# A change to a kernel

A Trainium2 kernel in raw Bass. Each change is traced through the code before it is run; then its result is given, and at the end why.

## The inputs

From the reference program:

~~~python
D_MODEL = 1024
BATCH = 1
SEQ = 512
DEPTH = 1
DEC_BATCH = 8
DEC_SEQ = 4
PAST_LEN = 2048
PAGE_SIZE = 128
HEAD_DIM = 64
ROT_DIM = HEAD_DIM // 4
ROPE_THETA = 500000.0
EPS = 1e-6
QB = 128
NEG = -1e30
A_HEADS = 8
A_PATTERNS = ((128, 1), (512, 4), (2048, 16))
A_BUF = 2048
B_HEADS = 8
B_KV = 2
B_REP = B_HEADS // B_KV
CMP_LEN = 32
CMP_STRIDE = 16
CMP_HIDDEN = 128
SEL_BLOCK = 64
SEL_TOPK = 16
WIN_B = 512
SEL_QB = 32
MEM_TOKENS = 256
MEM_HEADS = 4
MEM_HEAD_DIM = 128
D_FF = 2816
CONV_W = 3
A_WIDTH = A_HEADS * HEAD_DIM
B_WIDTH = B_HEADS * HEAD_DIM
IN_SIZES = (A_WIDTH, A_WIDTH, A_WIDTH, B_WIDTH, 6 * B_KV * HEAD_DIM, 3 * B_HEADS, 2 * D_MODEL)
IN_TOTAL = sum(IN_SIZES)
kernel_name = 'hybrid_dilated_nsa_memxattn_convffn_step'
~~~

The reference program's inputs, by name, type and shape:

~~~text
x_prompt: float32 [1, 512, 1024]
x_sample: float32 [8, 4, 1024]
cache_a_kv: float32 [1, 8, 2048, 2, 8, 64]
cache_b_kv: float32 [1, 160, 128, 4, 2, 64]
cache_b_win: float32 [1, 8, 512, 2, 2, 64]
cache_mem_kv: float32 [1, 8, 256, 2, 4, 128]
cache_ffn_conv: float32 [1, 8, 2, 5632]
page_table: int32 [8, 16]
mem_prompt: float32 [1, 256, 1024]
g_mix: float32 [1, 1024]
w_in: float32 [1, 1024, 4888]
g_qa: float32 [1, 64]
g_ka: float32 [1, 64]
g_qb: float32 [1, 64]
g_kb: float32 [1, 3, 64]
pe_cmp: float32 [1, 2, 32, 64]
w_cmp1: float32 [1, 2, 2048, 128]
w_cmp2: float32 [1, 2, 128, 64]
w_br_a: float32 [1, 512, 1024]
w_br_b: float32 [1, 512, 1024]
w_o: float32 [1, 1024, 1024]
g_xattn: float32 [1, 1024]
g_mem: float32 [1, 1024]
w_mq: float32 [1, 1024, 512]
w_mkv: float32 [1, 1024, 1024]
g_mq: float32 [1, 128]
g_mk: float32 [1, 128]
w_mo: float32 [1, 512, 1024]
g_ffn: float32 [1, 1024]
w_ffn_up: float32 [1, 1024, 5632]
w_conv: float32 [1, 3, 5632]
b_conv: float32 [1, 5632]
w_ffn_down: float32 [1, 2816, 1024]
~~~

## The kernel

This version passes the check below. Parts that the changes do not touch are left out, as marked.

~~~python
from contextlib import ExitStack
import numpy as np
import concourse.bass as bass
from concourse import mybir
F32 = mybir.dt.float32
I32 = mybir.dt.int32
ALU = mybir.AluOpType
ACT = mybir.ActivationFunctionType
AX_X = mybir.AxisListType.X
ds = bass.ds
P = 128
D = 1024
KD = D // P
T = 512
QT = T // P
NSEQ, S = 8, 4
SN = NSEQ * S
NT = T + SN
HALF = NT // 2
PAST, PAGE = 2048, 128
NPAGE = PAST // PAGE
HD = 64
EPS = 1e-6
NEG = -1e30
SCALE = HD ** -0.5
# ... lines 26 to 33 left out
NCMP_P, NCMP_S = 31, 127
# ... lines 35 to 41 left out
def rope_tables():
    pos = np.concatenate([np.arange(T), np.tile(PAST + np.arange(S), NSEQ)]).astype(np.float32)
# ... lines 44 to 46 left out
    for p in range(P):
        if p % HD < 16:
            cos[p], sin[p] = np.cos(ang[:, p % 8]), np.sin(ang[:, p % 8]) * (-1 if p % HD < 8 else 1)
# ... lines 50 to 54 left out
def constants():
# ... lines 56 to 59 left out
    c["head_ones"] = (q // HD == k // HD).astype(np.float32)
# ... lines 61 to 68 left out
    c["mask_cmp"] = np.where(seen, 0.0, NEG).astype(np.float32).reshape(QT, P, NCMP_P).transpose(1, 0, 2)
    c["cmp_live"] = np.ascontiguousarray((tok >= 31).astype(np.float32).reshape(QT, P).T)
# ... lines 71 to 85 left out
    cs = 16 * np.arange(NCMP_S)
# ... lines 87 to 90 left out
    c["earlier"] = np.broadcast_to((j[None, :] < j[:, None]).astype(np.float32).reshape(-1), (P, NBLK * NBLK)).astype(np.float32)
# ... lines 92 to 94 left out
    c["token_of_row"] = pick.transpose(1, 0, 2).reshape(SN, 2 * P)
# ... lines 96 to 99 left out
def tiles(w):
    k, n = w.shape
    return w.reshape(k // P, P, n // P, P).transpose(2, 1, 0, 3)
def by_partition(v):
    return v.reshape(-1, P).T
def lay_out(x_prompt, x_sample, cache_a_kv, cache_b_kv, cache_b_win, cache_mem_kv, cache_ffn_conv, page_table,
            mem_prompt, g_mix, w_in, g_qa, g_ka, g_qb, g_kb, pe_cmp, w_cmp1, w_cmp2, w_br_a, w_br_b, w_o, g_xattn,
            g_mem, w_mq, w_mkv, g_mq, g_mk, w_mo, g_ffn, w_ffn_up, w_conv, b_conv, w_ffn_down):
    a = dict(constants())
    feature = lambda x: x.reshape(-1, D).T.reshape(KD, P, -1).transpose(1, 0, 2)
    a["x"] = np.concatenate([feature(x_prompt), feature(x_sample)], 2)
    a["mem"] = feature(mem_prompt)
    w = w_in[0]
    at = np.cumsum([0, 512, 512, 512, 512, 768, 24, 2048])
    qa, ka, va, qb, kvb, gb, gm = (w[:, at[i]:at[i + 1]] for i in range(7))
    qb = qb.reshape(D, 2, 4, HD).transpose(0, 2, 1, 3).reshape(D, 512)
    gb = gb.reshape(D, 3, 2, 4).transpose(0, 1, 3, 2).reshape(D, 24)
    kv = [kvb[:, i * P:(i + 1) * P] for i in range(6)]
    a["w_proj"] = tiles(np.concatenate([qa, ka, qb, kv[0], kv[2], kv[4], kv[1]], 1))
    a["w_val"] = np.concatenate([va, kv[3], kv[5], gb], 1).reshape(KD, P, VCOL).transpose(1, 0, 2)
    a["w_memk"] = tiles(w_mkv[0][:, :512])
    a["w_memv"] = w_mkv[0][:, 512:].reshape(KD, P, 512).transpose(1, 0, 2)
# ... lines 122 to 126 left out
    a["w_cmp1"] = w_cmp1[0].reshape(2, 2, 8, 2 * HD, P).transpose(3, 0, 1, 2, 4)
    a["pe_cmp"] = pe_cmp[0].reshape(2, 2, 8, 2 * HD).transpose(3, 0, 2, 1)
    k2 = np.zeros((P, 2, P), np.float32)
    k2[:, 0, :HD] = k2[:, 1, HD:] = w_cmp2[0, 0]
    a["w_cmp2"] = np.concatenate([k2.reshape(P, 2 * P), w_cmp2[0, 1]], 1)
    gates = tiles(gm)
    br_a = tiles(w_br_a[0])
    br_b = tiles(w_br_b[0].reshape(2, 4, HD, D).transpose(1, 0, 2, 3).reshape(512, D))
# ... lines 135 to 149 left out
    cw = w_conv[0].reshape(3, 2 * KF, P).transpose(2, 1, 0)
    a["w_conv"] = np.concatenate([cw, b_conv[0].reshape(2 * KF, P).T[:, :, None]], 2)
    a["ffn_past"] = cache_ffn_conv[0].reshape(NSEQ, 2, 2 * KF, P).transpose(3, 2, 0, 1)
    ka_, va_ = cache_a_kv[0, :, :, 0], cache_a_kv[0, :, :, 1]
    a["past_ka"] = ka_[:, KEYS_A].reshape(NSEQ, NKEY_A, 4, P).transpose(0, 2, 3, 1)
# ... lines 155 to 161 stand in the diff
    a["past_vw"] = cache_b_win[0, :, :, 1].reshape(NSEQ, 4, P, P).transpose(0, 2, 1, 3).reshape(NSEQ, P, 512)
    a["past_km"] = cache_mem_kv[0, :, :, 0].transpose(0, 3, 2, 1)
    a["past_vm"] = cache_mem_kv[0, :, :, 1].reshape(NSEQ, 2, P, 512).transpose(0, 2, 1, 3)
    a["page_table"] = page_table.reshape(1, -1).astype(np.int32)
# ... lines 166 to 171 left out
def lay_back(o):
    y = o["o_y"].transpose(2, 1, 0).reshape(NT, D)
    z = o["o_z"].transpose(2, 1, 0)
    va = np.concatenate([o["o_va"].transpose(1, 0, 2).reshape(T, 512), o["o_vas"]])
    vb = np.concatenate([o["o_vb"].transpose(1, 0, 2).reshape(T, 256), o["o_vbs"]])
    ka = z[:, KA:KA + 4].reshape(NT, 8, HD)
    new_a = np.stack([ka, va.reshape(NT, 8, HD)], 1)
    head = lambda v: v.reshape(NT, 2, HD)
# ... lines 180 to 182 left out
    mv = o["o_mv"].transpose(1, 0, 2).reshape(MTOK, MH, MHD)
    conv = o["o_conv"].transpose(2, 1, 0).reshape(18, 2 * FF)
    smp = lambda v: v[T:].reshape((1, NSEQ, S) + v.shape[1:])
    pro = lambda v: v[:T].reshape((1, 1, T) + v.shape[1:])
    out = (y[:T].reshape(1, T, D), y[T:].reshape(NSEQ, S, D), pro(new_a), pro(new_b), pro(new_w),
           np.stack([mk, mv], 1)[None, None], conv[:2].reshape(1, 1, 2, 2 * FF),
           smp(new_a), smp(new_b), smp(new_w), conv[2:].reshape(1, NSEQ, 2, 2 * FF))
# ... lines 190 to 192 left out
        self.engine, self.sem, self.n, self.offset = engine, sem, 0, None
    def done(self, instruction):
        instruction.then_inc(self.sem, 1)
        self.n += 1
        return self.n
    def wait(self, n=None):
        n = self.n if n is None else n
        self.engine.wait_ge(self.sem, n if self.offset is None else self.offset + n)
def halves(ap):
    return ap.rearrange("p (a b) -> p a b", a=2)
def reciprocal_root(dve, act, who, v, y, t, v_ready, y_ready, n, steps=None):
# ... lines 204 to 208 left out
    else:
        dve.wait_ge(y_ready, 2 * n + 2)
        steps.done(dve.scalar_tensor_tensor(out=t, in0=v, scalar=-0.5, in1=y, op0=ALU.mult, op1=ALU.mult))
# ... lines 212 to 214 left out
        steps.done(dve.scalar_tensor_tensor(out=y, in0=t, scalar=1.5, in1=y, op0=ALU.add, op1=ALU.mult))
        steps.wait()
def project(nc, d, m, sem):
    at, ps = m.at, m.ps
# ... lines 219 to 261 left out
    stored = sem("proj_stored")
    m.h_ready, m.z_full, m.z_out, m.tile_done = h_ready, z_full, z_out, tile_done
    m.val_full, m.val_out, m.sample_out, m.gate_ready, m.stored = val_full, val_out, sample_out, gate_ready, stored
# ... lines 265 to 285 left out
    def store_tiles(sp):
        sp.wait_ge(tile_done, NJOB)
        sp.dma_start(d["o_z"], m.z[:, :, :]).then_inc(stored, 16)
        sp.dma_start(d["o_mk"], m.mk[:, :, :]).then_inc(stored, 16)
    def store_values(sp):
        sp.wait_ge(val_out, NVAL)
        sp.wait_ge(sample_out, 1)
        sp.dma_start(d["o_va"], m.va[:, 0:QT, :]).then_inc(stored, 16)
        sp.dma_start(d["o_vas"], m.va[0:SN, QT, :]).then_inc(stored, 16)
        sp.dma_start(d["o_vb"], m.vb[:, 0:QT, :]).then_inc(stored, 16)
        sp.dma_start(d["o_vbs"], m.vb[0:SN, QT, :]).then_inc(stored, 16)
        sp.dma_start(d["o_mv"], m.mv[:, :, :]).then_inc(stored, 16)
    m.store_tiles, m.store_values = store_tiles, store_values
    def on_pool(pool):
        for k in range(1, KD):
# ... lines 301 to 304 left out
            pool.tensor_tensor(mem_sum[:, :], a, hm[:, k, 0:MTOK], ALU.add).then_inc(mem_summed, 1)
# ... lines 306 to 370 left out
    def on_pe(pe):
# ... lines 372 to 393 left out
        def product(j):
# ... lines 395 to 462 left out
        for kind, n in WORK:
            product(n) if kind == "tile" else values(n)
            if (kind, n) == ("tile", 3):
                columns()
    def on_dve(dve):
        step = Steps(dve, dve_step)
        def mean_of(r):
# ... lines 470 to 474 left out
            if r in ("x", "mem"):
                dve.tensor_scalar(dst, src, 1.0 / D, EPS, ALU.mult, ALU.add).then_inc(v_ready, 1)
            elif r < NTILE:
                dve.scalar_tensor_tensor(out=dst, in0=src, scalar=1.0 / HD, in1=halves(eps_v[:, :]),
                                         op0=ALU.mult, op1=ALU.add).then_inc(v_ready, 1)
            else:
                dve.tensor_scalar(dst, src, 1.0 / MHD, EPS, ALU.mult, ALU.add).then_inc(v_ready, 1)
        def refined(r, out):
# ... lines 483 to 488 left out
            step.done(dve.scalar_tensor_tensor(out=out, in0=bend[:, n], scalar=1.5, in1=y,
                                               op0=ALU.add, op1=ALU.mult))
        def rope(j):
# ... lines 492 to 498 left out
            dve.tensor_tensor(m.z[:, t, :], m.z[:, t, :], shuffled[:, :], ALU.add).then_inc(roped, 1)
# ... lines 500 to 511 left out
        for k in range(1, KD):
# ... lines 513 to 516 left out
            dve.tensor_tensor(x_sum[:, :], a, x_squares[:, k % 4, :], ALU.add).then_inc(summed, 1)
# ... lines 518 to 558 left out
    def scale_h(dve, t):
        n = slice(t * P, min((t + 1) * P, NT))
        dve.tensor_tensor(h[:, :, n], h[:, :, n],
                          x_root[:, n].unsqueeze(1).broadcast_to([P, KD, n.stop - n.start]), ALU.mult)\
            .then_inc(m.h_scaled, 1)
    def finish_values(dve, step):
        for t in [QT] + list(range(QT)):
            n = SN if t == QT else P
            dve.wait_ge(val_out, SAMPLE + 1 if t == QT else VAL + t + 1)
            part = m.gate[0:n, t, :]
            step.done(dve.tensor_scalar(part, part, 1.0, None, ALU.add))
            step.wait()
            dve.reciprocal(part, part).then_inc(gate_ready, 1)
# ... lines 572 to 576 left out
def attend_prompt(nc, d, m, sem):
    at, ps = m.at, m.ps
# ... lines 579 to 582 left out
    pages, w1 = at(17016, 2, NPAGE, 256), at(25208, 2, 2, 8, P)
# ... lines 584 to 586 left out
    p_second, p_inner, p_bent, p_hid = (at(31064 + 128 * n, 2, 2, 32) for n in range(4))
    score, prob_t = at(31608, 4, 2, T), at(35704, 2, 2, T)
    kc, c_max, c_sum = at(37752, C), at(37784, QT, 8), at(37816, QT, 8)
# ... lines 590 to 597 stand in the diff
    begun, cleared = sem("prompt_begun"), sem("prompt_cleared")
    chunked_ready, bias_ready = sem("chunked_ready"), sem("bias_ready")
    s_full, s_dve, s_act = sem("s_full"), sem("s_dve"), sem("s_act")
# ... lines 601 to 607 stand in the diff
    dve_step, pool_step = sem("prompt_dve_step"), sem("prompt_pool_step")
    copied = sem("sample_copied")
    m.table_in, m.proj_full, m.proj_free, m.s_full, m.s_dve, m.s_act = table_in, proj_full, proj_free, s_full, s_dve, s_act
    m.pv_done, m.t_out, m.o_out, m.copied = pv_done, t_out, o_out, copied
    O_BANK, PROJ = 6, 7
    P_PROJ, P_SMALL, C_SCORES, C_TURN = 1, 5, 7, 10
# ... lines 614 to 626 stand in the diff
        if t < U:
            s_users.append(("unit", t))
        if t == P_SMALL:
# ... lines 630 to 632 left out
        s_users += [("small", s) for s in range(NSEQ) if seq_step(s) + 3 == t]
# ... lines 634 to 647 left out
    def keys_of(i):
        j, kind, _ = units[i]
        return KA + j if kind == DIL else KS if kind == SLC else KW
# ... lines 651 to 664 stand in the diff
    m.turns_done, m.units = len(t_users), U
    def on_sync(sp):
        def load_pages(s):
            for p4 in range(NPAGE // 4):
                at = s * NPAGE + 4 * p4
                _, found = nc.values_load_multi_w_load_instructions(
                    table[0:1, at:at + 4], engines=(mybir.EngineType.SP,), min_val=0,
                    max_val=d["pages_cmp"].shape[0] - 1)
                for c, page in enumerate(found):
                    sp.dma_start(pages[:, s % 2, 4 * p4 + c, :],
                                 d["pages_cmp"][ds(page, 1)].rearrange("a p n -> p (a n)"))\
                        .then_inc(page_in[s % 2], 16)
# ... lines 677 to 681 left out
        sp.dma_start(w1, d["w_cmp1"]).then_inc(w_in, 16)
        sp.dma_start(w2, d["w_cmp2"]).then_inc(w_in, 16)
        sp.dma_start(mask_cmp, d["mask_cmp"]).then_inc(w_in, 16)
        sp.dma_start(live, d["cmp_live"]).then_inc(w_in, 16)
        sp.wait_ge(table_in, 16)
        sp.wait_ge(m.z_full, m.NJOB)
        load_pages(0)
        m.store_tiles(sp)
# ... lines 690 to 699 stand in the diff
        pool.memset(c_score[:, :, :, 31:32], 0.0).then_inc(cleared, 1)
        pool.memset(vc[:, :, :], 0.0).then_inc(cleared, 1)
        pool.wait_ge(m.val_out, m.NVAL)
# ... lines 703 to 707 left out
        step = Steps(pool, pool_step)
        def bend(a, b, n):
            pool.wait_ge(proj_free, n)
            step.done(pool.tensor_tensor(b, a, a, ALU.mult))
            step.wait()
            step.done(pool.tensor_scalar(b, b, CUBE, 1.0, ALU.mult, ALU.add))
            step.wait()
            pool.tensor_tensor(b, b, a, ALU.mult).then_inc(inner_ready, 1)
        for kv in range(2):
            bend(p_hid[:, kv, :, 0:C], p_inner[:, kv, :, 0:C], kv + 1)
        for s in range(NSEQ):
            for kv in range(2):
                bend(hid[:, s % 2, kv, :, 0:NCMP_S], inner[:, kv, :, 0:NCMP_S], 2 + 2 * s + kv + 1)
    def on_act(act):
        def exps(i):
            n = width(i)
            act.wait_ge(s_dve, s_done_count(("unit", i)))
            for e in range(2):
                last = act.activation(score[:, i % 4, e, 0:n], score[:, i % 4, e, 0:n], ACT.Exp,
                                      bias=low[:, i % 4, e:e + 1], scale=-1.0,
# ... lines 728 to 735 left out
        def prompt_second():
            act.wait_ge(bias_ready, 1)
            for kv in range(2):
                act.activation(p_second[:, kv], grouped(p_parts(kv)[1][:, 0:64]), ACT.Identity,
                               bias=m.cmp_bias[:, kv:kv + 1]).then_inc(second_ready, 1)
# ... lines 741 to 745 left out
        def prompt_small():
# ... lines 747 to 751 left out
            for r in range(4):
                rows, e = slice(32 * r, 32 * r + C), r % 2
                last = act.activation(vc[rows, r // 2, e * HD:(e + 1) * HD],
# ... lines 755 to 762 stand in the diff
            act.activation(bent[:, kv, :, 0:NCMP_S], inner[:, kv, :, 0:NCMP_S], ACT.Tanh, scale=GELU_IN)\
                .then_inc(bent_ready, 1)
        def small(s):
            user, n = ("small", s), NCMP_S
# ... lines 767 to 770 left out
        for t in range(STEPS + 4):
            if t < U:
                exps(t)
            if t == P_PROJ + 2:
# ... lines 775 to 780 left out
                act.activation(v, v, ACT.Exp, scale=SCALE).then_inc(c_exp, 1)
            for s in range(NSEQ):
# ... lines 783 to 789 stand in the diff
            if t == C_TURN:
                act.wait_ge(t_full, t_index["cmp", 0] + 1)
                act.copy(c_prob_t[:, :, :], ps[:, 4:6, :]).then_inc(t_out, 1)
            if t == P_PROJ:
# ... lines 794 to 800 stand in the diff
            n = s_index[user]
            if n >= 2:
# ... lines 803 to 805 left out
        def scores(i):
            _, _, qt = units[i]
            b, n = s_slot(("unit", i)), width(i)
            for e in range(2):
                half = slice(e * HD, (e + 1) * HD)
# ... lines 811 to 825 left out
        def values(i):
# ... lines 827 to 830 left out
            for k in range(qt + 1):
                for e in range(2):
                    half = slice(e * HD, (e + 1) * HD)
                    v = m.va[:, k, j * P + e * HD:j * P + (e + 1) * HD] if kind == DIL else \
                        m.vb[:, k, (kind == WIN) * P + e * HD:(kind == WIN) * P + (e + 1) * HD]
# ... lines 836 to 845 left out
        def prompt_project():
            pe.wait_ge(chunked_ready, 9)
            for kv in range(2):
                for r in range(2):
                    for s1 in range(8):
                        last = pe.matmul(p_parts(kv)[r], w1[:, kv, r, s1, :], chunked[:, kv, s1, :],
                                         start=(s1 == 0), stop=(s1 == 7))
            last.then_inc(proj_full, 1)
        def prompt_small():
# ... lines 855 to 859 left out
            for r in range(4):
                e = r % 2
                last = pe.matmul(ps[32 * r:32 * r + C, b, P + e * HD:P + (e + 1) * HD], p_hid[:, 1, e, 0:C],
                                 w2[:, 2 * P:2 * P + HD], start=True, stop=True)
            last.then_inc(s_full, 1)
        def cmp_scores():
            b = s_slot(("cmp", 0))
            pe.wait_ge(s_act, 1)
            for qt in range(QT):
                for j in range(4):
                    for e in range(2):
                        half = slice(e * HD, (e + 1) * HD)
# ... lines 872 to 875 left out
        def cmp_turn():
            pe.wait_ge(c_prob, 1)
            t_slot(("cmp", 0))
            for qt in range(QT):
                for b in range(2):
                    last = pe.transpose(ps[:, 4 + b, qt * P:(qt + 1) * P],
                                        c_score[:, qt, 4 * b:4 * b + 4, :].rearrange("p a c -> p (a c)"),
# ... lines 883 to 897 stand in the diff
            pe.wait_ge(hid_ready, 2 + 2 * s + 2)
            for e in range(2):
                pe.matmul(ps[:, b, 0:n], w2[:, e * P:(e + 1) * P], hid[:, s % 2, 0, e, 0:n],
                          start=(e == 0), stop=(e == 1))
            for e in range(2):
                last = pe.matmul(ps[0:n, b, P + e * HD:P + (e + 1) * HD], hid[:, s % 2, 1, e, 0:n],
                                 w2[:, 2 * P:2 * P + HD], start=True, stop=True)
            last.then_inc(s_full, 1)
        pe.wait_ge(m.tile_done, m.NJOB)
        for t in range(STEPS + 4):
# ... lines 908 to 915 left out
            for s in range(NSEQ):
                if seq_step(s) + 3 == t:
                    small(s)
            for n in range(pieces_before(t), pieces_before(t + 1)):
                piece(n)
# ... lines 921 to 926 left out
            if t == P_PROJ:
                pe.wait_ge(w_in, 16 * 4)
                prompt_project()
    def on_dve(dve):
        step = Steps(dve, dve_step)
        def evict(i):
# ... lines 933 to 939 left out
            for e in range(2):
                dve.sem_inc(begun, 1)
                last = dve.tensor_tensor_reduce(score[:, i % 4, e, 0:n], ps[:, b + e, 0:n], mask, -SCALE, 3e38,
                                                ALU.add, ALU.min, low[:, i % 4, e:e + 1])
# ... lines 944 to 965 left out
        def prompt_first():
            dve.wait_ge(proj_full, 1)
            for kv in range(2):
                step.done(dve.tensor_copy(m.cmp_bias[:, kv:kv + 1], p_parts(kv)[0][:, 64:65]))
            step.wait()
            for kv in range(2):
                last = dve.tensor_tensor(m.cmp_bias[:, kv:kv + 1], m.cmp_bias[:, kv:kv + 1],
                                         p_parts(kv)[1][:, 65:66], ALU.add)
            last.then_inc(bias_ready, 1)
        def prompt_add():
            dve.wait_ge(second_ready, 2)
            for kv in range(2):
                dve.tensor_tensor(p_hid[:, kv, :, 0:C], p_second[:, kv, :, 1:32],
                                  grouped(p_parts(kv)[0][:, 0:64])[:, :, 0:C], ALU.add).then_inc(proj_free, 1)
        def prompt_hidden():
            for kv in range(2):
                a = p_hid[:, kv, :, 0:C]
                dve.wait_ge(bent_ready, kv + 1)
                dve.scalar_tensor_tensor(out=a, in0=p_bent[:, kv, :, 0:C], scalar=1.0, in1=a, op0=ALU.add,
                                         op1=ALU.mult).then_inc(hid_ready, 1)
        def add(s, kv):
# ... lines 987 to 994 stand in the diff
            dve.scalar_tensor_tensor(out=a, in0=bent[:, kv, :, 0:NCMP_S], scalar=1.0, in1=a, op0=ALU.add,
                                     op1=ALU.mult).then_inc(hid_ready, 1)
        def cmp_evict():
# ... lines 998 to 1001 left out
            dve.wait_ge(w_in, 16 * 4)
            dve.wait_ge(s_full, s_index[user] + 1)
            for e in range(2):
                src = ps[:, b + e, :].rearrange("p (q j c) -> p q j c", q=QT, c=32)
                last = dve.tensor_tensor(by_e[:, e, :, :, 0:C], src[:, :, :, 0:C],
                                         mask_cmp[:, :, :].unsqueeze(2).broadcast_to([P, QT, 4, C]), ALU.add)
# ... lines 1008 to 1011 left out
            for qt in range(QT):
                last = dve.tensor_tensor(v[:, qt], v[:, qt], c_max[:, qt, :].unsqueeze(2).broadcast_to([P, 8, C]),
                                         ALU.subtract)
            last.then_inc(c_ready, 1)
        def cmp_weigh():
            v = c_score[:, :, :, 0:C]
            dve.wait_ge(c_exp, 1)
            step.done(dve.tensor_reduce(c_sum[:, :, :], v, AX_X, ALU.add))
# ... lines 1020 to 1033 left out
        for kv, tile in enumerate((KC, VC)):
            v = m.z[:, tile, 0:T].rearrange("p (c s t) -> p t s c", s=8, t=2)
            for g in range(2):
                for s2 in range(2):
                    dst = chunked[s2 * HD:(s2 + 1) * HD, kv, :, 32 * g:32 * g + 32]
                    dve.tensor_copy(dst, v[g * HD:(g + 1) * HD, s2]).then_inc(chunked_ready, 1)
        dve.wait_ge(mask_in, 48)
        dve.tensor_copy(chunked[:, :, :, 64:66], pe_col[:, :, :, :]).then_inc(chunked_ready, 1)
        m.finish_values(dve, step)
        dve.wait_ge(m.gate_ready, QT + 1)
# ... lines 1044 to 1050 stand in the diff
            if t < U:
                evict(t)
            if t == P_PROJ + 1:
                prompt_add()
            if 0 <= t - 1 < U:
# ... lines 1056 to 1067 stand in the diff
                cmp_weigh()
            if t >= 3 and t - 3 < U and units[t - 3][2] == QT - 1 and units[t - 3][1] != SLC:
                j, kind, _ = units[t - 3]
                take_output(2 * j + (kind == WIN))
    return on_sync, on_pool, on_act, on_pe, on_dve
def attend_sample(nc, d, m, sem):
    at, ps = m.at, m.ps
    dil, win, pages = at(0, 2, 4, 1024), at(8704, 4, 512), at(17016, 4, NPAGE, P)
# ... lines 1076 to 1082 left out
    pick, overlap, same = at(45372, 2 * P)[0:SN], at(45628, NBLK)[0:NCMP_S], at(45661, P)
    forced, earlier, gate_pick = at(45789, NBLK), at(45822, NBLK * NBLK), at(46911, 24)
# ... lines 1085 to 1126 left out
    def load_constants(sp):
        for dst, name in ((mask_dil, "mask_sdil"), (mask_win, "mask_swin"), (pick, "token_of_row"),
                          (overlap, "overlap"), (same, "same_query"), (forced, "forced"), (earlier, "earlier"),
                          (gate_pick, "gate_of_row")):
            sp.dma_start(dst, d[name]).then_inc(const_in, 16)
        sp.dma_start(mask_own, d["mask_own"]).then_inc(const_in, 16)
    m.load_constants = load_constants
    def load_pages(queue, engine, g, c, i, source, landed=None):
        at = (4 * g + i) * NPAGE + 4 * c
        _, found = nc.values_load_multi_w_load_instructions(
            table[0:1, at:at + 4], engines=(engine,), min_val=0, max_val=d["pages_ks"].shape[0] - 1)
        for k, page in enumerate(found):
            queue.dma_start(pages[:, i, 4 * c + k, :], d[source][ds(page, 1)].rearrange("a p n -> p (a n)"))\
# ... lines 1140 to 1146 left out
    def values_unit(queue, g, v):
        u, n = 8 * g + 4 + v, 512 * min(2, 7 - 2 * v)
        queue.wait_ge(dil_used, u - 1)
        queue.dma_start(dil[:, u % 2, :, 0:n],
                        d["past_va"][4 * g:4 * g + 4, :, 1024 * v:1024 * v + n].rearrange("n p f -> p n f"))\
# ... lines 1152 to 1162 stand in the diff
        sp.wait_ge(m.copied, 4)
        keys_unit(sp, 0, 0)
        keys_unit(sp, 0, 1)
# ... lines 1166 to 1178 left out
    def on_pool(pool):
# ... lines 1180 to 1183 left out
        pool.wait_ge(m.stored, 16 * 7)
# ... lines 1185 to 1188 left out
        for g in range(2):
            for e in range(2):
                half = slice(e * HD, (e + 1) * HD)
# ... lines 1192 to 1201 left out
        for g in range(2):
            if g == 0:
                pool.wait_ge(m.pv_done, m.dilated_done)
            else:
# ... lines 1206 to 1212 stand in the diff
            else:
                for c in range(2, 4):
                    pool.wait_ge(v_used, c + 1)
# ... lines 1216 to 1225 left out
    def on_act(act):
# ... lines 1227 to 1237 left out
        def exp(n, which, scores, scale):
            act.wait_ge(low_ready, n)
            act.activation(scores, scores, ACT.Exp, bias=low(which), scale=scale, accum_out=total(which))\
# ... lines 1241 to 1246 left out
        def near(g):
            act.wait_ge(cmp_low, g + 1)
            act.activation(s_cmp[:, 0:NCMP_S], ps[:, NEAR, 0:NCMP_S], ACT.Exp, bias=low(C), scale=SCALE,
                           accum_out=total(C)).then_inc(cmp_exp, 1)
        def turned_cmp(g):
            act.wait_ge(tc_full, g + 1)
            act.copy(t_cmp[0:NCMP_S, :], ps[0:NCMP_S, NEAR, TC:TC + P]).then_inc(tc_out, 1)
# ... lines 1254 to 1294 left out
    def on_pe(pe):
        def gates(first, last):
            for q in range(first, last):
                n, half = divmod(q, 2)
                if q == 0:
                    pe.wait_ge(m.h_scaled, QT + 1)
# ... lines 1301 to 1315 left out
        def page_scores(g, c):
# ... lines 1317 to 1323 left out
            for i in range(4):
                last = pe.matmul(ps[rows(i), 2 + (c + 1) % 2, :], q_nsa[:, g, rows(i)],
                                 pages[:, i, 4 * c:4 * c + 4, :], start=True, stop=True)
            last.then_inc(slc_full, 1)
        def near_scores(g):
# ... lines 1329 to 1336 left out
            for i in range(4):
                last = pe.matmul(ps[rows(i), NEAR, 0:NCMP_S], q_nsa[:, g, rows(i)], m.skc[:, 4 * g + i, 0:NCMP_S],
# ... lines 1339 to 1351 left out
        def turn_cmp(g):
            pe.wait_ge(cmp_prob, g + 1)
            pe.transpose(ps[0:NCMP_S, NEAR, TC:TC + P], s_cmp[:, 0:NCMP_S], m.ident[:, :]).then_inc(tc_full, 1)
        def importances(g):
            pe.wait_ge(tc_out, g + 1)
            pe.matmul(ps[:, NEAR, IMP:IMP + NBLK], t_cmp[0:NCMP_S, :], overlap[:, :], start=True, stop=True)\
# ... lines 1358 to 1362 left out
        def turn(g, b):
# ... lines 1364 to 1370 left out
            if b == 7:
# ... lines 1372 to 1374 left out
                last = pe.transpose(ps[0:NCMP_S, bank, 2 * P:3 * P], s_cmpg[:, 0:NCMP_S], m.ident[:, :])
# ... lines 1376 to 1400 left out
        def nsa_values(g):
            pe.wait_ge(turn_act, 4 * g + 4)
            pe.wait_ge(turn_dve, 4 * g + 4)
            pe.matmul(ps[:, 1, 0:P], t_slc[0:SN, NPAGE, :], m.vbs[:, 0:P], start=True, stop=False)
            pe.matmul(ps[:, 1, 0:P], t_win[0:SN, 4, :], m.vbs[:, P:2 * P], start=False, stop=False)
            for i in range(4):
                pe.matmul(ps[rows(i), 1, 0:P], t_cmpg[0:NCMP_S, rows(i)], m.svc[0:NCMP_S, 4 * g + i, :],
# ... lines 1408 to 1414 left out
            for c in range(4):
                pe.wait_ge(pages_in[c], 512 * g + CHUNK_C[c] + 256)
                for k in range(4 * c, 4 * c + 4):
                    for i in range(4):
                        last = pe.matmul(ps[rows(i), 1, 0:P], t_slc[:, k, rows(i)], pages[:, i, k, :],
                                         start=False, stop=(k == NPAGE - 1))
# ... lines 1421 to 1432 left out
        pe.wait_ge(m.proj_free, 2 + 2 * NSEQ)
# ... lines 1434 to 1468 left out
    def on_dve(dve):
        step = Steps(dve, dve_step)
        def masked(out, src, mask, where):
            return dve.tensor_tensor_reduce(out, src, mask, -SCALE, 3e38, ALU.add, ALU.min, where)
        def window(g):
            dve.wait_ge(win_full, g + 1)
            masked(s_win[:, 0:512], ps[:, 2, :], mask_win[:, :], low_w[:, 0:1]).then_inc(win_out, 1)
        def near(g):
            dve.wait_ge(near_full, g + 1)
            step.done(dve.tensor_reduce(low(C), ps[:, NEAR, 0:NCMP_S], AX_X, ALU.max))
            step.done(masked(s_dil[:, NKEY_A:], ps[:, NEAR, NEW_D:NEW_D + SN], mask_own[:, g, 0, :], low_a[:, 2:3]))
            step.done(masked(s_win[:, 512:], ps[:, NEAR, NEW_W:NEW_W + SN], mask_own[:, g, 2, :], low_w[:, 1:2]))
            step.done(dve.tensor_tensor(s_slc[:, PAST:], ps[:, NEAR, NEW_S:NEW_S + SN], mask_own[:, g, 1, :],
                                        ALU.add))
# ... lines 1483 to 1485 left out
            step.done(dve.tensor_reduce(gate3[:, :], gates[:, :].rearrange("p (b h) -> p b h", b=3), AX_X, ALU.add))
# ... lines 1487 to 1495 left out
        def cmp_weights(g):
# ... lines 1497 to 1499 left out
            dve.tensor_scalar(s_cmp[:, 0:NCMP_S], s_cmp[:, 0:NCMP_S], factor(C), None, ALU.mult)\
                .then_inc(cmp_prob, 1)
            dve.wait_ge(cmp_prob, g + 1)
            step.done(dve.tensor_scalar(s_cmpg[:, 0:NCMP_S], s_cmp[:, 0:NCMP_S], gate3[:, 0:1], None, ALU.mult))
        def select(g):
            dve.wait_ge(points_full, g + 1)
            dve.tensor_tensor(points[:, :], ps[:, NEAR, PTS:PTS + NBLK], forced[:, :], ALU.add)\
# ... lines 1507 to 1517 left out
            step.done(dve.tensor_tensor(beats, beats, ties, ALU.add))
            step.wait()
            step.done(dve.tensor_reduce(drop[:, :], beats, AX_X, ALU.add))
# ... lines 1521 to 1524 left out
            step.done(dve.tensor_tensor(past, past, drop[:, 0:32].unsqueeze(2).broadcast_to([P, 32, 64]),
                                        ALU.add))
            step.done(dve.tensor_tensor(block_max[:, 0:32], block_max[:, 0:32], drop[:, 0:32], ALU.add))
# ... lines 1528 to 1545 left out
        def scores(g):
            window(g)
# ... lines 1548 to 1562 left out
        def take_turn(g, b):
            dve.wait_ge(turn_full, NTURN * g + b + 1)
            bank = ps[:, turn_bank(b), :]
            if b == 7:
                dve.tensor_copy(t_win[0:SN, 4, :], bank[0:SN, 0:P])
                dve.tensor_copy(t_slc[0:SN, NPAGE, :], bank[0:SN, P:2 * P])
                last = dve.tensor_copy(t_cmpg[0:NCMP_S, :], bank[0:NCMP_S, 2 * P:3 * P])
# ... lines 1570 to 1580 left out
        def spread(g):
            dve.wait_ge(so_full, g + 1)
            for e in range(2):
                half = slice(e * HD, (e + 1) * HD)
# ... lines 1585 to 1602 left out
def finish(nc, d, m, sem):
    at, ps = m.at, m.ps
# ... lines 1605 to 1608 left out
    km, vm = at(0, NSEQ, MH, MTOK), at(17016, NSEQ, 2, 512)
# ... lines 1610 to 1617 left out
    CW = 2 + T + NSEQ * 6
# ... lines 1619 to 1639 left out
    stored = sem("finish_stored")
# ... lines 1641 to 1663 left out
    def on_sync(sp):
        for c in range(N_BR + CLOSE_RING, N_ALL):
# ... lines 1666 to 1668 left out
            if c == N_O + CLOSE_RING:
                sp.wait_ge(merged_ready, KD)
                sp.wait_ge(m.stored, 16 * 7)
# ... lines 1672 to 1674 left out
        sp.dma_start(d["o_conv"], last_u[:, :, :]).then_inc(stored, 16)
        for n in range(KD):
            sp.wait_ge(acc_out[n % 2], out_count(T_DOWN + n))
            sp.dma_start(d["o_y"][:, n, :], x[:, n, :]).then_inc(stored, 16)
        sp.wait_ge(stored, 16 * (KD + 1))
        sp.wait_ge(m.stored, 16 * 7)
    def on_pool(pool):
        def sum_squares(base, of):
            pool.wait_ge(squared, base + 2)
            pool.tensor_tensor(acc[:, :], of[:, 0, :], of[:, 1, :], ALU.add).then_inc(summed, 1)
            for k in range(2, KD):
                pool.wait_ge(squared, base + k + 1)
                pool.wait_ge(summed, base // KD * (KD - 1) + k - 1)
                pool.tensor_tensor(acc[:, :], acc[:, :], of[:, k, :], ALU.add).then_inc(summed, 1)
# ... lines 1689 to 1718 left out
    def on_act(act):
# ... lines 1720 to 1738 left out
        def exps(n):
# ... lines 1740 to 1743 left out
            if n == X_UNIT:
                act.activation(prob[:, n % 2, 2, :], ps[:, b, 0:MTOK], ACT.Exp, bias=low[:, n % 2, 0:1],
                               accum_out=total[:, n % 2, 0:1]).then_inc(ms_exp, 1)
                return
            for i in range(QT):
                last = act.activation(prob[:, n % 2, i, :], ps[:, b + i // 2, (i % 2) * MTOK:(i % 2 + 1) * MTOK],
                                      ACT.Exp, bias=low[:, n % 2, i:i + 1], accum_out=total[:, n % 2, i:i + 1])
# ... lines 1751 to 1802 left out
    def on_pe(pe):
# ... lines 1804 to 1808 left out
        def tile(t, parts, rhs, cut=HALF, ready=None):
# ... lines 1810 to 1812 left out
            k, total_k = 0, sum(n for _, _, n in parts)
            for chunk, w0, n in parts:
# ... lines 1815 to 1956 left out
    def on_dve(dve):
        step = Steps(dve, dve_step)
        def refine(n, slot):
# ... lines 1960 to 1965 left out
            dve.scalar_tensor_tensor(out=y, in0=t, scalar=1.5, in1=y, op0=ALU.add, op1=ALU.mult)\
# ... lines 1967 to 1971 left out
        def add_to_x(k, t):
            dve.wait_ge(acc_full, t + 1)
            dve.tensor_tensor(halves(x[:, k, :]), halves(x[:, k, :]), pair(t), ALU.add).then_inc(acc_out[t % 2], 1)
        dve.tensor_scalar(g_q[:, :], m.g_memh[:, 1:2], MSCALE, None, ALU.mult)
        dve.wait_ge(m.gate_out, 4 * KD)
        for n in range(KD):
            for b, to in ((0, merged[:, n, :]), (1, branch_b)):
                dve.wait_ge(acc_full, 2 * n + b + 1)
                dve.scalar_tensor_tensor(out=halves(to), in0=halves(sig[:, b * KD + n, :]), scalar=1.0, in1=pair(b),
                                         op0=ALU.add, op1=ALU.mult).then_inc(acc_out[b], 1)
            dve.wait_ge(acc_out[0], n + 1)
            dve.wait_ge(acc_out[1], n + 1)
            dve.tensor_tensor(merged[:, n, :], merged[:, n, :], branch_b, ALU.add).then_inc(merged_ready, 1)
            dve.wait_ge(merged_ready, n + 1)
        dve.wait_ge(x_in, 16)
        for n in range(KD):
            dve.wait_ge(acc_full, T_O + n + 1)
            dve.scalar_tensor_tensor(out=halves(x[:, n, :]), in0=pair(T_O + n), scalar=0.5, in1=halves(x[:, n, :]),
                                     op0=ALU.mult, op1=ALU.add).then_inc(acc_out[n % 2], 1)
# ... lines 1991 to 1993 left out
        dve.tensor_scalar(halves(eps_v[:, :]), ps[:, 4:6, 0:HALF], EPS / D, EPS * EPS, ALU.mult, ALU.add)\
            .then_inc(eps_ready, 1)
        dve.wait_ge(eps_ready, 1)
        def head_mean(j):
            dve.wait_ge(sum_full, 2 + j)
            b = 4 if j % 2 else 6
            dve.scalar_tensor_tensor(out=halves(mean[:, j % 2, :]), in0=ps[:, b:b + 2, 0:HALF], scalar=1.0 / MHD,
                                     in1=halves(eps_v[:, :]), op0=ALU.mult, op1=ALU.add).then_inc(v_ready, 1)
# ... lines 2002 to 2075 left out
        dve.tensor_scalar(halves(mean[:, 0, :]), ps[:, 4:6, 0:HALF], 1.0 / D, EPS, ALU.mult, ALU.add)\
# ... lines 2077 to 2081 left out
        for f in range(KF):
# ... lines 2083 to 2095 left out
            for p in range(2):
# ... lines 2097 to 2099 left out
                step.done(dve.tensor_scalar(cc, row[:, 0:C0], w[:, 0:1], w[:, 3:4], ALU.mult, ALU.add))
            for j in (1, 2):
                for p in range(2):
                    w, cc, row = w_conv[:, f + p * KF, :], c[:, p, 0:C0], u[:, f % 2, p, :]
                    step.wait(step.n - 1 + (j == 2) * p)
                    last = dve.scalar_tensor_tensor(out=cc, in0=row[:, j:j + C0], scalar=w[:, j:j + 1], in1=cc,
                                                    op0=ALU.mult, op1=ALU.add)
# ... lines 2107 to 2123 left out
def program(nc, d):
    with ExitStack() as ctx:
        def sem(name):
            return ctx.enter_context(nc.semaphore(name))
# ... lines 2128 to 2132 left out
        m.ps = ctx.enter_context(nc.psum_tensor("ps", [P, 8, 512], F32))
        m.oa = sb("attended", [P, 8, NT])
        m.ones, m.ident = sb("ones_sb", [P, P]), sb("ident_sb", [P, P])
        m.cmp_bias = sb("cmp_bias", [P, 2])
# ... lines 2137 to 2142 left out
        def at(first, *shape):
            v = arena[:, first:first + int(np.prod(shape))]
            if len(shape) == 1:
                return v
            names = "abcde"[:len(shape)]
            return v.rearrange(f"p ({' '.join(names)}) -> p {' '.join(names)}", **dict(zip(names, shape)))
        m.at = at
        m.z, m.va, m.vb, m.gate = at(0, NTILE, NT), at(8704, QT + 1, 512), at(11264, QT + 1, 256), at(12544, QT + 1, 24)
        m.h, m.x_root, m.h_scaled = at(12664, KD, NT), at(45820, NT), sem("h_scaled")
# ... lines 2152 to 2190 left out
~~~

## The check

Each version is built for the chip and then run in the instruction-level simulator with its race detector on. The run must end, and the outputs must be finite and agree with the reference within bounds. A version can fail by a data race, a semaphore race, a deadlock, NaN or inf, wrong values, a read of memory that it has not written, or a refusal by the build. The simulator fills memory that was never written with NaN and refuses most reads of bytes that still belong to an earlier tile.

## Change 1, to the kernel above

~~~diff
--- before.py
+++ after.py
@@ -155,7 +155,7 @@
     a["past_va"] = va_[:, KEYS_A].reshape(NSEQ, 7, P, 512).transpose(0, 2, 1, 3).reshape(NSEQ, P, 7 * 512)
     pg = cache_b_kv[0]
     n_phys = pg.shape[0]
-    a["pages_cmp"] = pg[:, :, 0:2].reshape(n_phys, 8, 8, 2, 2, 2, HD).transpose(0, 3, 6, 4, 5, 2, 1).reshape(n_phys, P, 256)
+    a["pages_cmp"] = pg[:, :, 0:2].reshape(n_phys, 4, 2, 8, 2, 2, 2, HD).transpose(0, 4, 7, 5, 6, 3, 2, 1).reshape(n_phys, P, 256)
     a["pages_ks"] = pg[:, :, 2].reshape(n_phys, PAGE, P).transpose(0, 2, 1)
     a["pages_v"] = pg[:, :, 3].reshape(n_phys, PAGE, P)
     a["past_kw"] = cache_b_win[0, :, :, 0].reshape(NSEQ, 512, P).transpose(0, 2, 1)
@@ -590,8 +590,9 @@
     low, total, factor = at(37848, 4, 2), at(37856, 4, 2), at(37864, 2, 2)
     chunked = at(37944, 2, 8, 66)
     c_prob_t, c_score = at(39000, 2, T), at(40024, QT, 8, 32)
-    second, inner, bent = at(41048, 2, 2, P), at(41560, 2, 2, P), at(42072, 2, 2, P)
+    second, inner, bent = at(41048, 2, 2, P // 2), at(41560, 2, 2, P), at(42072, 2, 2, P)
     hid = at(42584, 2, 2, 2, P)
+    w_both, x_next = at(43772, 2, 8, P), at(45820, 2, 16, 64)
     table = m.table
     table_in, w_in, mask_in = sem("table_in_p"), sem("prompt_w_in"), sem("prompt_const_in")
     page_in = [sem(f"cmp_page_in{i}") for i in range(2)]
@@ -601,7 +602,7 @@
     e_done, p_ready = sem("e_done"), sem("p_ready")
     t_full, t_out = sem("t_full"), sem("t_out")
     pv_done, o_full, o_out = sem("pv_done"), sem("o_full"), sem("o_out")
-    proj_full, proj_free = sem("proj_full"), sem("proj_free")
+    proj_full, proj_free, diffs_ready = sem("proj_full"), sem("proj_free"), sem("diffs_ready")
     second_ready, inner_ready = sem("second_ready"), sem("inner_ready")
     bent_ready, hid_ready = sem("bent_ready"), sem("hid_ready")
     c_ready, c_exp, c_prob = sem("c_ready"), sem("c_exp"), sem("c_prob")
@@ -614,13 +615,17 @@
     STEPS = U + 3
     def width(i):
         return (units[i][2] + 1) * P
-    PIECES = NSEQ * 4
+    BOTH, EVEN, ODD = range(3)
+    PIECES = NSEQ * 6
     def pieces_before(t):
-        return min(PIECES, max(0, (t - 4) * 3 // 4))
-    def step_of(piece):
+        return min(PIECES, max(0, (t - 4) * 9 // 8))
+    def step_of(s, kv, product):
+        piece = 6 * s + 3 * kv + product
         return next(t for t in range(STEPS) if pieces_before(t + 1) > piece)
     def seq_step(s):
-        return step_of(4 * s + 3)
+        return step_of(s, 1, ODD)
+    def products(s, kv):
+        return 1 + 2 * s + kv + 1
     assert pieces_before(STEPS) == PIECES
     s_users = []
     for t in range(STEPS + 4):
@@ -651,14 +656,16 @@
     def queries_of(i):
         j, kind, _ = units[i]
         return QA + j if kind == DIL else QB + j
-    def parts(kv):
-        v = ps[:, PROJ, :].rearrange("p (r g c) -> p r g c", r=2, g=2)
-        return v[:, 0], v[:, 1]
+    def part(product):
+        return ps[:, PROJ, P * product:P * product + P].rearrange("p (g i) -> p g i", g=2)
+    def page_view(s, kv):
+        return pages[:, s % 2].rearrange("p n (v a w i) -> p v w a n i", v=2, a=16, w=2)[:, kv]
     def p_parts(kv):
         v = ps[:, PROJ, kv * 132:(kv + 1) * 132].rearrange("p (r c) -> p r c", r=2)
         return v[:, 0], v[:, 1]
     def grouped(v):
         return v.rearrange("p (g c) -> p g c", g=2)
+    m.products = products
     m.s_uses, m.s_dve_uses = len(s_users), sum(not k for k in by_act)
     m.last_scores = s_index["unit", U - 1] + 1
     m.dilated_done = units.index((3, DIL, QT - 1)) + 1
@@ -690,10 +697,8 @@
         m.store_values(sp)
         load_pages(1)
         sp.wait_ge(m.stored, 16 * 7)
-        sp.wait_ge(m.h_scaled, QT + 1)
-        m.load_constants(sp)
         for s in range(2, NSEQ):
-            sp.wait_ge(proj_full, 1 + 2 * (s - 2) + 2)
+            sp.wait_ge(proj_full, products(s - 2, 1))
             load_pages(s)
     def on_pool(pool):
         pool.wait_ge(m.tile_done, m.NJOB)
@@ -755,8 +760,8 @@
                                       ps[rows, b, P + e * HD:P + (e + 1) * HD], ACT.Copy, scale=0.5)
             last.then_inc(s_act, 1)
         def second_half(s, kv):
-            act.wait_ge(proj_full, 1 + 2 * s + kv + 1)
-            act.activation(second[:, kv], parts(kv)[1], ACT.Identity, bias=m.cmp_bias[:, kv:kv + 1])\
+            act.wait_ge(proj_full, products(s, kv))
+            act.activation(second[:, kv], part(BOTH), ACT.Identity, bias=m.cmp_bias[:, kv:kv + 1])\
                 .then_inc(second_ready, 1)
         def bend(s, kv):
             act.wait_ge(inner_ready, 2 + 2 * s + kv + 1)
@@ -783,7 +788,7 @@
                 if seq_step(s) + 3 == t:
                     small(s)
                 for kv in range(2):
-                    if step_of(4 * s + 2 * kv + 1) + 1 == t:
+                    if step_of(s, kv, ODD) + 1 == t:
                         bend(s, kv)
             if 0 <= t - 2 < U:
                 take_turned(t - 2)
@@ -794,7 +799,7 @@
                 prompt_second()
             for s in range(NSEQ):
                 for kv in range(2):
-                    if step_of(4 * s + 2 * kv + 1) == t:
+                    if step_of(s, kv, ODD) == t:
                         second_half(s, kv)
     def on_pe(pe):
         def s_slot(user):
@@ -883,15 +888,23 @@
                                         m.ident[:, :])
             last.then_inc(t_full, 1)
         def piece(n):
-            s, kv, r = n // 4, n // 2 % 2, n % 2
-            if n % 4 == 0:
-                pe.wait_ge(page_in[s % 2], 16 * NPAGE * (s // 2 + 1))
-            if r == 0:
+            s, kv, product = n // 6, n // 3 % 2, n % 3
+            if product == BOTH:
+                if kv == 0:
+                    pe.wait_ge(page_in[s % 2], 16 * NPAGE * (s // 2 + 1))
                 pe.wait_ge(proj_free, 2 + 2 * s + kv)
-            x = pages[:, s % 2].rearrange("p n (v e s c) -> p v s e n c", v=2, e=2, s=8)
+            if product == BOTH:
+                pe.wait_ge(diffs_ready, 1)
+            else:
+                pe.wait_ge(diffs_ready, 1 + 2 * s + kv + 1)
+            x = page_view(s, kv).rearrange("p w (e s) n i -> p w s e n i", e=2)
+            follows = x_next[:, kv].rearrange("p (e s) i -> p s e i", e=2)
             for s1 in range(8):
-                last = pe.matmul(parts(kv)[r], w1[:, kv, r, s1, :], x[:, kv, s1], start=(s1 == 0), stop=(s1 == 7))
-            if r == 1:
+                w, rhs, out = {BOTH: (w_both[:, kv, s1, :], x[:, 1, s1], part(BOTH)),
+                               EVEN: (w1[:, kv, 0, s1, :], x[:, 0, s1], part(EVEN)),
+                               ODD: (w1[:, kv, 1, s1, :], follows[:, s1, :, 0:63], part(ODD)[:, :, 0:63])}[product]
+                last = pe.matmul(out, w, rhs, start=(s1 == 0), stop=(s1 == 7))
+            if product == ODD:
                 last.then_inc(proj_full, 1)
         def small(s):
             b, n = s_slot(("small", s)), NCMP_S
@@ -987,8 +1000,27 @@
             dve.wait_ge(second_ready, 2 + 2 * s + kv + 1)
             if s >= 2:
                 dve.wait_ge(s_full, s_index["small", s - 2] + 1)
-            dve.tensor_tensor(hid[:, s % 2, kv, :, 0:NCMP_S], second[:, kv, :, 1:P], parts(kv)[0][:, :, 0:NCMP_S],
+            dve.wait_ge(proj_full, products(s, kv))
+            window = hid[:, s % 2, kv].rearrange("p e (i w) -> p w e i", w=2)
+            dve.tensor_tensor(window[:, 0], part(EVEN), second[:, kv], ALU.add)
+            dve.tensor_tensor(window[:, 1, :, 0:63], part(ODD)[:, :, 0:63], second[:, kv, :, 0:63],
                               ALU.add).then_inc(proj_free, 1)
+        def weights_of_both():
+            dve.wait_ge(w_in, 16 * 4)
+            dve.wait_ge(m.stored, 16 * 7)
+            dve.wait_ge(m.h_scaled, QT + 1)
+            dve.tensor_tensor(w_both[:, :, :, :], w1[:, :, 0], w1[:, :, 1], ALU.add).then_inc(diffs_ready, 1)
+        def differences(s, kv):
+            x = page_view(s, kv)
+            dve.wait_ge(page_in[s % 2], 16 * NPAGE * (s // 2 + 1))
+            if s >= 1:
+                dve.wait_ge(proj_full, products(s - 1, kv))
+            after = x_next[:, kv].rearrange("p a (n i) -> p a n i", i=4)
+            step.done(dve.tensor_tensor(after[:, :, :, 0:3], x[:, 0, :, :, 1:4], x[:, 1, :, :, 0:3], ALU.subtract))
+            step.done(dve.tensor_tensor(after[:, :, 0:NPAGE - 1, 3], x[:, 0, :, 1:NPAGE, 0],
+                                        x[:, 1, :, 0:NPAGE - 1, 3], ALU.subtract))
+            step.wait()
+            dve.tensor_tensor(x[:, 0], x[:, 0], x[:, 1], ALU.subtract).then_inc(diffs_ready, 1)
         def hidden(s, kv):
             a = hid[:, s % 2, kv, :, 0:NCMP_S]
             dve.wait_ge(bent_ready, 2 + 2 * s + kv + 1)
@@ -1044,7 +1076,7 @@
         for t in range(STEPS + 4):
             for s in range(NSEQ):
                 for kv in range(2):
-                    if step_of(4 * s + 2 * kv + 1) + 1 == t:
+                    if step_of(s, kv, ODD) + 1 == t:
                         add(s, kv)
             if t == P_PROJ + 1:
                 prompt_first()
@@ -1056,12 +1088,18 @@
                 weigh(t - 1)
             if t == 1:
                 m.scale_h(dve, QT - 1)
+            if t == P_PROJ + 1:
+                weights_of_both()
             if t == P_PROJ + 3:
                 prompt_hidden()
             for s in range(NSEQ):
                 for kv in range(2):
-                    if step_of(4 * s + 2 * kv + 1) + 2 == t:
+                    if step_of(s, kv, ODD) + 2 == t:
                         hidden(s, kv)
+            for s in range(NSEQ):
+                for kv in range(2):
+                    if step_of(s, kv, EVEN) - 1 == t:
+                        differences(s, kv)
             if t == C_SCORES:
                 cmp_evict()
             if t == C_SCORES + 1:
@@ -1152,11 +1190,12 @@
             .then_inc(dil_in[u % 2], 16)
     def on_sync(sp):
         SP = mybir.EngineType.SP
-        sp.wait_ge(m.proj_full, 1 + 2 * (NSEQ - 2) + 2)
+        sp.wait_ge(m.proj_full, m.products(NSEQ - 2, 1))
         for i in range(2):
             for c in range(4):
                 load_pages(sp, SP, 0, c, i, "pages_ks", None if c < 2 else early_in[c - 2])
-        sp.wait_ge(m.proj_full, 1 + 2 * NSEQ)
+        sp.wait_ge(m.proj_full, m.products(NSEQ - 1, 1))
+        m.load_constants(sp)
         for c in range(CLOSE_RING):
             m.load_chunk(sp, c)
         sp.wait_ge(m.s_full, m.last_scores)
@@ -1206,7 +1245,7 @@
                 pool.wait_ge(win_used, 1)
             load_window(g, "past_kw")
             if g == 0:
-                pool.wait_ge(m.proj_full, 1 + 2 * NSEQ)
+                pool.wait_ge(m.proj_full, m.products(NSEQ - 1, 1))
                 for i in range(2, 4):
                     for c in range(2, 4):
                         load_pages(pool, POOL, 0, c, i, "pages_ks")
~~~

### Trace

1. The hunks in order.
 - `pages_cmp`: the free order of a page becomes kv, g, s, w, i (256 wide).
 - Buffers: `second` shrinks to 2×2×64. `w_both` is 43772..45820 and `x_next` is 45820..47868.
 - Semaphore `diffs_ready` is new.
 - `PIECES` is 48, the rate is 9 per 8 steps, and `step_of(s, kv, product)` and `products` are new.
 - `part(product)` (bank 7, 128 columns each) and `page_view` replace `parts`.
 - Prompt SP: the `h_scaled` wait and `load_constants` go, and the page-reload wait is rewritten.
 - ACT: `second_half` reads `part(BOTH)`, and its steps move.
 - PE: `piece` has three products. DVE: `add` is rewritten, with `weights_of_both` and `differences` new.
 - Sample SP: `load_constants` comes after the last `proj_full`. The pool wait is renamed.

2. Layout. The tokens of a page split as 4×2×8×2 (i, w, s, t). The transpose `(0,4,7,5,6,3,2,1)` gives n, t, HD, kv, g, s, w, i, so the partition is t·64+HD as before, and chunk c = 2i+w. `(v a w i)` with a=16 covers g and s, and 2·16·2·4 = 256. `(e s)` with e=2 splits a in the right order.

3. Algebra, with E_i and O_i the even and odd chunks. The wanted results are hid[2i] = W0·E_i + W1·O_i and hid[2i+1] = W0·O_i + W1·E_{i+1}. BOTH is (W0+W1)·O_i, EVEN is W0·(E_i−O_i), ODD is W1·(E_{i+1}−O_i). The sums match. The bias sits once in `second`, which is added to both. Differences are fp32, so the rounding changes only slightly, though block selection is a discrete consumer.

4. `x_next`. For i inside a page, `after[..., 0:3]` takes E at 1:4 minus O at 0:3. Across pages, column 3 of pages 0..14 takes E of the next page. Entry 63 is never written. Is it read? ODD uses `follows[:, s1, :, 0:63]` and `add` uses `0:63`, so it is not.

5. In-place hazard. The last DVE operation overwrites E while the first two read it. `step.done` twice and `step.wait()` come before it. PE's BOTH may run beside it, but reads `x[:, 1]`, which occupies different 16-byte groups from `x[:, 0]`. EVEN waits `diffs_ready` at 1+2s+kv+1: for (0,0) that is 2 (weights 1, difference 1); for (3,1) it is 9; for (7,1) it is 17.

6. Schedule. `pieces_before` is 0 at 4, 1 at 5, 2 at 6, 3 at 7, 4 at 8, 7 at 11, 9 at 12. Piece 0 runs at t=4, EVEN of (0,0) at t=5, ODD at t=6. `differences(0,0)` is at t=4, after `weights_of_both` at t=2. With 48 units (three kinds, four j, four qt; the list itself is not printed) STEPS is 51 and 47·9//8 = 52, capped at 48, so the assertion holds. Piece 47 falls at t=46, `small(7)` at 49, within 55.

7. Could a double step put ODD and the next BOTH together, so PE waits for an `add` that comes later? Double steps are t=11+8k with pieces 7+9k and 8+9k, always EVEN and ODD. BOTH is therefore at least one step after ODD. DVE's `add` leads step ODD+1 and needs ACT's `second_half` at the end of step ODD, which needs only that ODD product. No cycle forms there.

8. `differences(s, kv)` waits `products(s-1, kv)`, e.g. (1,0): 2, reached by ODD of (0,0) at t=6; EVEN of (1,0) is piece 7 at t=11, so the difference is at t=10. For (7,1) it waits 15, ODD of (6,1) being piece 41. The producer is five pieces ahead of the piece served. Pages for s need `products(s-2, 1)`, earlier still.

9. `weights_of_both` at t=2 waits `w_in` 64, `stored` 112 and `h_scaled` 5. SP issues its seven stores after `load_pages(0)` and depends only on projection results, so 7·16 = 112 arrives. `scale_h(QT-1)` is issued at t=1 on this same DVE. The other four tiles' calls are in unprinted lines; the printed loop has none after t=2.

10. Bank 7. BOTH waits `proj_free` 2+2s+kv (2 first, 3 for kv=1, 17 last). ACT waits `proj_full` after ODD, and DVE's `add` waits `second_ready`, so PE, ACT and DVE never meet in the bank. `start` in EVEN and ODD clears accumulation bits across the bank, but BOTH's group is already complete; the Trainium skill's PSUM page says the data stay. The columns are disjoint and 384 ≤ 512.

11. `add` increments `proj_free` only on its second operation. The first also writes `hid` and reads bank 7. VectorE's queue is strict FIFO and, per the Trainium skill's VectorE page, an operation starts only once the previous one's pipe is empty, so the second's completion covers the first. Together they write 64+63 = 127 columns, just what `bend` reads. `second` is rewritten only after ODD of the next s, whose BOTH waited for `proj_free`.

12. Operand legality. Every DVE view has at most three free dimensions ([16,16,4], [16,16,3], [2,8,128]), and only one input is in PSUM. All start at partition 0. Matmul counts are 128 against 2·16·4, and 126 against 2·63.

13. Page reuse. `load_pages(s)` waits `products(s-2, 1)`: s=2 waits 3, s=7 waits 13. ODD of that sequence implies both its differences and all PE reads are finished. DVE's `page_in` waits (256, 512, ...) precede the next loads through the same chain, so no later increment can meet them early.

14. Arena overlap. `x_next` starts where `x_root` is (45820..46364), read by `scale_h`; the `h_scaled` wait on DVE precedes every `differences`. Sample constants (`pick` at 45372 up to `gate_pick` ending 46935) overlap both new buffers, and that is why `load_constants` moved. Its guard `products(7, 1)` = 17 is the last ODD, after the last reads of `w_both` and `x_next`. The arena's length and the owners of 46935..47868 are in unprinted lines, and so are those of most of 43772..45372; `stored` 112 covers outgoing stores there.

15. Removed waits. SP loses `h_scaled`, but 17 on `proj_full` implies it, since BOTH waited `diffs_ready` ≥ 1, raised after that wait. The const readers belong to the sample phase; SP's waits ahead of the loads are met by PE's prompt pieces, so a later load only delays them. Sample pages i=0,1 (17016..21112) take slot 0, last used by s=6, guarded by `products(6, 1)` = 15. Slot 1's use by i=2,3 waits for 17.

16. Weighing. No fault follows from the printed lines. The riskiest new access is DVE's in-place write of `x[:, 0]` against PE, closed by `pe.wait_ge(diffs_ready, 1 + 2 * s + kv + 1)`. Next is the reuse of 43772..47868, closed where visible by the `stored`, `h_scaled` and final `proj_full` waits. The remaining doubt is an unseen arena neighbour. The forecast is a pass.

Verdict before the run: it passes the check (chance of passing: 77 in 100).

### Result

The version passed the check. It also gave the right result on a Trainium2 chip.

## Why change 1 passed

A near version failed with a data race:

~~~text
PsumBankConflict: PSUM bank conflict (core 0): PE WRITE(ps) and the earlier Activation READ(ps) both use PSUM bank 7, partitions 0-31, and nothing orders them: the earlier instruction is Activation instruction #161 and engine PE is only synchronized with Activation instructions through #157.
Prior Instruction I-6594 : ACT Activation wait:S[proj_full]>=2 out=[dt.float32@arena_set+41048:[[48224, 128], [1, 128]]] in=[dt.float32@ps_set+3584:[[4096, 128], [1, 128]], dt.float32@cmp_bias_set:[[2, 128], [1, 1]], 1, 0] func=ActivationFunctionType.Identity  update:S[second_ready]++1
[cut]
~~~

From that version to this one (the hunks that bear on the fault; 5 others are left out):

~~~diff
--- before.py
+++ after.py
@@ -625,6 +625,6 @@
     def seq_step(s):
         return step_of(s, 1, ODD)
-    def products(s, kv, product):
-        return 1 + 4 * s + 2 * kv + (1 if product == BOTH else 2)
+    def products(s, kv):
+        return 1 + 2 * s + kv + 1
     assert pieces_before(STEPS) == PIECES
     s_users = []
@@ -761,5 +761,5 @@
             last.then_inc(s_act, 1)
         def second_half(s, kv):
-            act.wait_ge(proj_full, products(s, kv, BOTH))
+            act.wait_ge(proj_full, products(s, kv))
             act.activation(second[:, kv], part(BOTH), ACT.Identity, bias=m.cmp_bias[:, kv:kv + 1])\
                 .then_inc(second_ready, 1)
@@ -800,5 +800,5 @@
             for s in range(NSEQ):
                 for kv in range(2):
-                    if step_of(s, kv, BOTH) == t:
+                    if step_of(s, kv, ODD) == t:
                         second_half(s, kv)
     def on_pe(pe):
@@ -905,5 +905,5 @@
                                ODD: (w1[:, kv, 1, s1, :], follows[:, s1, :, 0:63], part(ODD)[:, :, 0:63])}[product]
                 last = pe.matmul(out, w, rhs, start=(s1 == 0), stop=(s1 == 7))
-            if product != EVEN:
+            if product == ODD:
                 last.then_inc(proj_full, 1)
         def small(s):
~~~

The easiest place to break is PSUM bank 7. BOTH, EVEN and ODD all write it, and ACT reads `part(BOTH)` from it. Here PE's `piece` raises `proj_full` only under `if product == ODD:`, and ACT waits `act.wait_ge(proj_full, products(s, kv))`, so its read starts after all three products of that (s, kv). The next BOTH waits `proj_free`, which `add` raises after waiting `second_ready`. Neither side of ACT's read overlaps a PE write.

The near version used `if product != EVEN:` and `products(s, kv, BOTH)`, so ACT could start after BOTH. The message shows this: the ACT Identity waits `proj_full>=2`, which is 1+0+0+1 for (0, 0). It writes arena 41048 (`second`, kv 0) and reads `ps_set+3584`, which is 7·512, bank 7. PE's next product there waits only for `diffs_ready`, raised by DVE, so nothing orders it behind ACT instruction #161. The message does not name the PE instruction; it is likely EVEN of (0, 0).

Disjoint columns do not help. The rule stands in the Trainium skill's PSUM page, and the message agrees: two engines on one bank and quadrant must be ordered, whatever the addresses. What the near version does on a chip was not run.

The trace in hindsight. The forecast was right. Step 10 decided it: "ACT waits `proj_full` after ODD" is exactly what the near version lacked. The `second_ready` to `proj_free` chain closes the other side, the next BOTH; the printed hunks show no change to it. Step 16 ranked the in-place difference as riskiest, but that place was closed as well.

Step 11 is false in "an operation starts only once the previous one's pipe is empty". The skill's VectorE page says an operation that is not held starts earlier, and all operands of `add` start at partition 0. The order rests on the strict FIFO queue.

The recounted values hold: 2, 9 and 17 for `diffs_ready`, 3, 13, 15 and 17 for `proj_full`, piece 47 at t=46, five pieces from 41 to 46. Steps 9 and 14 rested partly on left-out lines (other `scale_h` calls, arena neighbours), step 6 on an assumed 48 units; the pass settles these for the simulator.

To carry over. When one PSUM bank is split among several matmul groups, check that each other engine's read of an early group waits for the last group in the bank, or that the later groups wait for that read, and that the next write to the bank waits for that read. Disjoint columns do not replace either wait.
